# Final MLP down projection reordered by token group, with the last norm and output stores pipelined behind it

A Trainium2 kernel in raw Bass, reviewed for correctness before it was run.

## The reference

~~~python
import math
import jax
import jax.numpy as jnp
from jax import lax
import numpy as np
D_MODEL = 1024
BATCH = 1
SEQ = 1024
DEPTH = 2
DEC_BATCH = 8
DEC_SEQ = 8
PAST_LEN = 8192
PAGE_SIZE = 128
N_EVEN = (DEPTH + 1) // 2
N_ODD = DEPTH // 2
RET_HEADS = 4
RET_DK = D_MODEL // 16
RET_DV = D_MODEL // 8
RET_KEY = RET_HEADS * RET_DK
RET_VALUE = RET_HEADS * RET_DV
RET_CHUNK = 128
ROPE_BASE = 10000.0
LRU_WIDTH = D_MODEL // 2
LRU_BLOCKS = 8
LRU_BLOCK = LRU_WIDTH // LRU_BLOCKS
CONV_W = 4
LRU_C = 8.0
GLA_HEADS = 4
GLA_KEY = D_MODEL // 2
GLA_VALUE = D_MODEL
GLA_DK = GLA_KEY // GLA_HEADS
GLA_DV = GLA_VALUE // GLA_HEADS
GLA_RANK = 16
GLA_TAU = 16.0
GLA_CHUNK = 64
D_FF = 4 * D_MODEL
EPS = 1e-6
EVEN_IN = 2 * RET_KEY + 2 * RET_VALUE + 2 * LRU_WIDTH
EVEN_SPLITS = (RET_KEY, 2 * RET_KEY, 2 * RET_KEY + RET_VALUE, 2 * RET_KEY + 2 * RET_VALUE,
               2 * RET_KEY + 2 * RET_VALUE + LRU_WIDTH)
EVEN_MIX = RET_VALUE + LRU_WIDTH
ODD_IN = 2 * GLA_KEY + 2 * GLA_VALUE + GLA_RANK
ODD_SPLITS = (GLA_KEY, 2 * GLA_KEY, 2 * GLA_KEY + GLA_VALUE, 2 * GLA_KEY + 2 * GLA_VALUE)
kernel_name = 'hybrid_retention_rglru_gla_decode_step'
def rmsnorm(x, g):
    xf = x.astype(jnp.float32)
    y = xf * lax.rsqrt(jnp.mean(xf * xf, axis=-1, keepdims=True) + EPS)
    return (y * g.astype(jnp.float32)).astype(x.dtype)
def head_rms(x):
    return x * lax.rsqrt(jnp.mean(x * x, axis=-1, keepdims=True) + EPS)
def rope(x, pos):
    half = x.shape[-1] // 2
    inv = ROPE_BASE ** (-jnp.arange(half, dtype=jnp.float32) / half)
    ang = pos.astype(jnp.float32)[:, None] * inv[None, :]
    cos = jnp.cos(ang)[None, :, None, :]
    sin = jnp.sin(ang)[None, :, None, :]
    x1, x2 = x[..., :half], x[..., half:]
    return jnp.concatenate([x1 * cos - x2 * sin, x1 * sin + x2 * cos], axis=-1)
def retention_chunked(q, k, v, s0):
    B, T, H, _ = q.shape
    C = math.gcd(T, RET_CHUNK)
    n = T // C
    lg = jnp.log1p(-jnp.exp2(-5.0 - jnp.arange(H, dtype=jnp.float32)))
    idx = jnp.arange(C, dtype=jnp.float32)
    rel = idx[:, None] - idx[None, :]
    decay_mask = jnp.where(rel[None] >= 0, jnp.exp(jnp.maximum(rel, 0.0)[None] * lg[:, None, None]), 0.0)
    q_decay = jnp.exp((idx + 1.0)[:, None] * lg[None, :])
    k_decay = jnp.exp((C - 1.0 - idx)[:, None] * lg[None, :])
    chunk_decay = jnp.exp(C * lg)
    def split(a):
        return a.reshape(B, n, C, H, a.shape[-1]).transpose(1, 0, 2, 3, 4)
    def step(s, blk):
        qc, kc, vc = blk
        scores = jnp.einsum('bihd,bjhd->bhij', qc, kc) * decay_mask[None]
        o = (jnp.einsum('bhij,bjhe->bihe', scores, vc)
             + jnp.einsum('bihd,bhde->bihe', qc * q_decay[None, :, :, None], s))
        s = (s * chunk_decay[None, :, None, None]
             + jnp.einsum('bjhd,bjhe->bhde', kc * k_decay[None, :, :, None], vc))
        return s, o
    s, o = lax.scan(step, s0, (split(q), split(k), split(v)))
    return o.transpose(1, 0, 2, 3, 4).reshape(B, T, H, -1), s
def gla_chunked(q, k, v, log_a, s0):
    B, T, H, _ = q.shape
    C = math.gcd(T, GLA_CHUNK)
    n = T // C
    causal = jnp.tril(jnp.ones((C, C), dtype=bool))
    def split(a):
        return a.reshape(B, n, C, H, a.shape[-1]).transpose(1, 0, 2, 3, 4)
    def step(s, blk):
        qc, kc, vc, gc = blk
        b = jnp.cumsum(gc, axis=1)
        diff = b[:, :, None] - b[:, None, :]
        w = jnp.exp(jnp.where(causal[None, :, :, None, None], diff, -jnp.inf))
        scores = jnp.einsum('bihd,bjhd,bijhd->bhij', qc, kc, w)
        o = (jnp.einsum('bhij,bjhe->bihe', scores, vc)
             + jnp.einsum('bihd,bhde->bihe', qc * jnp.exp(b), s))
        b_last = b[:, -1]
        s = (s * jnp.exp(b_last)[..., None]
             + jnp.einsum('bjhd,bjhe->bhde', kc * jnp.exp(b_last[:, None] - b), vc))
        return s, o
    s, o = lax.scan(step, s0, (split(q), split(k), split(v), split(log_a)))
    return o.transpose(1, 0, 2, 3, 4).reshape(B, T, H, -1), s
def causal_conv(x, buf, w, bias):
    T = x.shape[1]
    full = jnp.concatenate([buf, x], axis=1)
    out = bias[None, None, :] + full[:, 0:T] * w[0]
    for i in range(1, CONV_W):
        out = out + full[:, i:i + T] * w[i]
    return out, full[:, -(CONV_W - 1):]
def rg_lru(x, h0, reset, w_a, b_a, w_i, b_i, lam):
    B, T, W = x.shape
    xb = x.reshape(B, T, LRU_BLOCKS, LRU_BLOCK)
    r = jax.nn.sigmoid(jnp.einsum('btnc,ncd->btnd', xb, w_a.astype(jnp.float32)).reshape(B, T, W) + b_a.astype(jnp.float32))
    i = jax.nn.sigmoid(jnp.einsum('btnc,ncd->btnd', xb, w_i.astype(jnp.float32)).reshape(B, T, W) + b_i.astype(jnp.float32))
    log_a = -LRU_C * r * jax.nn.softplus(-lam.astype(jnp.float32))
    a = jnp.exp(log_a)
    mult = jnp.where(reset[None, :, None], 1.0, jnp.sqrt(-jnp.expm1(2.0 * log_a)))
    b = mult * (i * x)
    b = b.at[:, 0].add(a[:, 0] * h0)
    def combine(lhs, rhs):
        a1, b1 = lhs
        a2, b2 = rhs
        return a1 * a2, a2 * b1 + b2
    _, h = lax.associative_scan(combine, (a, b), axis=1)
    return h, h[:, -1]
def even_mixer(h, pos, ret_s, lru_h, conv_buf, w_in, w_out, conv_w, conv_b, w_a, b_a, w_i, b_i, lam):
    B, T, _ = h.shape
    proj = (h @ w_in).astype(jnp.float32)
    q, k, v, g, xr, xg = jnp.split(proj, EVEN_SPLITS, axis=-1)
    q = rope(q.reshape(B, T, RET_HEADS, RET_DK), pos)
    k = rope(k.reshape(B, T, RET_HEADS, RET_DK), pos) * (RET_DK ** -0.5)
    v = v.reshape(B, T, RET_HEADS, RET_DV)
    ret_o, ret_new = retention_chunked(q, k, v, ret_s.astype(jnp.float32))
    ret_out = jax.nn.silu(g) * head_rms(ret_o).reshape(B, T, RET_VALUE)
    xc, conv_new = causal_conv(xr, conv_buf.astype(jnp.float32), conv_w.astype(jnp.float32), conv_b.astype(jnp.float32))
    hr, lru_new = rg_lru(xc, lru_h.astype(jnp.float32), pos == 0, w_a, b_a, w_i, b_i, lam)
    lru_out = hr * jax.nn.gelu(xg)
    mix = jnp.concatenate([ret_out, lru_out], axis=-1).astype(h.dtype) @ w_out
    return mix, ret_new.astype(ret_s.dtype), lru_new.astype(lru_h.dtype), conv_new.astype(conv_buf.dtype)
def odd_mixer(h, gla_s, w_in, w_gate2, b_gate, norm_w, w_out):
    B, T, _ = h.shape
    proj = (h @ w_in).astype(jnp.float32)
    q, k, v, r, glr = jnp.split(proj, ODD_SPLITS, axis=-1)
    q = q.reshape(B, T, GLA_HEADS, GLA_DK) * (GLA_DK ** -0.5)
    k = k.reshape(B, T, GLA_HEADS, GLA_DK)
    v = v.reshape(B, T, GLA_HEADS, GLA_DV)
    gate_logit = glr @ w_gate2.astype(jnp.float32) + b_gate.astype(jnp.float32)
    log_a = (jax.nn.log_sigmoid(gate_logit) / GLA_TAU).reshape(B, T, GLA_HEADS, GLA_DK)
    o, s_new = gla_chunked(q, k, v, log_a, gla_s.astype(jnp.float32))
    o = head_rms(o) * norm_w.astype(jnp.float32)
    mix = (jax.nn.silu(r) * o.reshape(B, T, GLA_VALUE)).astype(h.dtype) @ w_out
    return mix, s_new.astype(gla_s.dtype)
def trunk(x, pos, ret_s, lru_h, conv_buf, gla_s, norm_mix, norm_mlp, norm_final,
          w_in_even, w_out_even, conv_w, conv_b, lru_w_a, lru_b_a, lru_w_i, lru_b_i, lru_lambda,
          w_in_odd, gla_w_gate2, gla_b_gate, gla_norm, w_out_odd, w_up, w_down):
    rets, lrus, convs, glas = [], [], [], []
    for layer in range(DEPTH):
        h = rmsnorm(x, norm_mix[layer])
        if layer % 2 == 0:
            e = layer // 2
            m, rs, lh, cb = even_mixer(h, pos, ret_s[e], lru_h[e], conv_buf[e], w_in_even[e], w_out_even[e],
                                       conv_w[e], conv_b[e], lru_w_a[e], lru_b_a[e], lru_w_i[e], lru_b_i[e],
                                       lru_lambda[e])
            rets.append(rs)
            lrus.append(lh)
            convs.append(cb)
        else:
            o = layer // 2
            m, gs = odd_mixer(h, gla_s[o], w_in_odd[o], gla_w_gate2[o], gla_b_gate[o], gla_norm[o], w_out_odd[o])
            glas.append(gs)
        x = x + m
        h = rmsnorm(x, norm_mlp[layer])
        x = x + jnp.square(jax.nn.relu(h @ w_up[layer])) @ w_down[layer]
    y = rmsnorm(x, norm_final)
    return y, jnp.stack(rets), jnp.stack(lrus), jnp.stack(convs), jnp.stack(glas)
def setup_inputs(seed: int = 0) -> dict:
    key = jax.random.key(seed)
    ks = jax.random.split(key, 28)
    def nrm(k, shape, scale):
        return jax.random.normal(k, shape, jnp.float32) * scale
    radius = jax.random.uniform(ks[20], (N_EVEN, LRU_WIDTH), jnp.float32, 0.9, 0.999)
    return {
        'x_prompt': nrm(ks[0], (BATCH, SEQ, D_MODEL), 1.0),
        'x_sample': nrm(ks[1], (DEC_BATCH, DEC_SEQ, D_MODEL), 1.0),
        'state_ret': nrm(ks[2], (N_EVEN, DEC_BATCH, RET_HEADS, RET_DK, RET_DV), 0.1),
        'state_lru': nrm(ks[3], (N_EVEN, DEC_BATCH, LRU_WIDTH), 0.5),
        'state_conv': nrm(ks[4], (N_EVEN, DEC_BATCH, CONV_W - 1, LRU_WIDTH), 1.0),
        'state_gla': nrm(ks[5], (N_ODD, DEC_BATCH, GLA_HEADS, GLA_DK, GLA_DV), 0.1),
        'norm_mix': 1.0 + nrm(ks[6], (DEPTH, D_MODEL), 0.02),
        'norm_mlp': 1.0 + nrm(ks[7], (DEPTH, D_MODEL), 0.02),
        'norm_final': 1.0 + nrm(ks[8], (D_MODEL,), 0.02),
        'w_in_even': nrm(ks[9], (N_EVEN, D_MODEL, EVEN_IN), D_MODEL ** -0.5),
        'w_out_even': nrm(ks[10], (N_EVEN, EVEN_MIX, D_MODEL), EVEN_MIX ** -0.5),
        'conv_w': nrm(ks[11], (N_EVEN, CONV_W, LRU_WIDTH), CONV_W ** -0.5),
        'conv_b': nrm(ks[12], (N_EVEN, LRU_WIDTH), 0.02),
        'lru_w_a': nrm(ks[13], (N_EVEN, LRU_BLOCKS, LRU_BLOCK, LRU_BLOCK), LRU_BLOCK ** -0.5),
        'lru_b_a': nrm(ks[14], (N_EVEN, LRU_WIDTH), 0.02),
        'lru_w_i': nrm(ks[15], (N_EVEN, LRU_BLOCKS, LRU_BLOCK, LRU_BLOCK), LRU_BLOCK ** -0.5),
        'lru_b_i': nrm(ks[16], (N_EVEN, LRU_WIDTH), 0.02),
        'lru_lambda': jnp.log(radius) - jnp.log1p(-radius),
        'w_in_odd': nrm(ks[17], (N_ODD, D_MODEL, ODD_IN), D_MODEL ** -0.5),
        'gla_w_gate2': nrm(ks[18], (N_ODD, GLA_RANK, GLA_KEY), GLA_RANK ** -0.5),
        'gla_b_gate': nrm(ks[19], (N_ODD, GLA_KEY), 0.02),
        'gla_norm': 1.0 + nrm(ks[21], (N_ODD, GLA_DV), 0.02),
        'w_out_odd': nrm(ks[22], (N_ODD, GLA_VALUE, D_MODEL), GLA_VALUE ** -0.5),
        'w_up': nrm(ks[23], (DEPTH, D_MODEL, D_FF), D_MODEL ** -0.5),
        'w_down': nrm(ks[24], (DEPTH, D_FF, D_MODEL), 0.5 * D_FF ** -0.5),
    }
def reference(x_prompt, x_sample, state_ret, state_lru, state_conv, state_gla,
              norm_mix, norm_mlp, norm_final, w_in_even, w_out_even, conv_w, conv_b,
              lru_w_a, lru_b_a, lru_w_i, lru_b_i, lru_lambda,
              w_in_odd, gla_w_gate2, gla_b_gate, gla_norm, w_out_odd, w_up, w_down):
    n_p = x_prompt.shape[0]
    dt = x_prompt.dtype
    pos_prompt = jnp.arange(x_prompt.shape[1], dtype=jnp.int32)
    pos_sample = PAST_LEN + jnp.arange(x_sample.shape[1], dtype=jnp.int32)
    ret0 = jnp.zeros((N_EVEN, n_p, RET_HEADS, RET_DK, RET_DV), dt)
    lru0 = jnp.zeros((N_EVEN, n_p, LRU_WIDTH), dt)
    conv0 = jnp.zeros((N_EVEN, n_p, CONV_W - 1, LRU_WIDTH), dt)
    gla0 = jnp.zeros((N_ODD, n_p, GLA_HEADS, GLA_DK, GLA_DV), dt)
    y_prompt, ret_p, lru_p, conv_p, gla_p = trunk(
        x_prompt, pos_prompt, ret0, lru0, conv0, gla0, norm_mix, norm_mlp, norm_final,
        w_in_even, w_out_even, conv_w, conv_b, lru_w_a, lru_b_a, lru_w_i, lru_b_i, lru_lambda,
        w_in_odd, gla_w_gate2, gla_b_gate, gla_norm, w_out_odd, w_up, w_down)
    y_sample, ret_s, lru_s, conv_s, gla_s = trunk(
        x_sample, pos_sample, state_ret, state_lru, state_conv, state_gla, norm_mix, norm_mlp, norm_final,
        w_in_even, w_out_even, conv_w, conv_b, lru_w_a, lru_b_a, lru_w_i, lru_b_i, lru_lambda,
        w_in_odd, gla_w_gate2, gla_b_gate, gla_norm, w_out_odd, w_up, w_down)
    return (y_prompt, y_sample, ret_p, ret_s, lru_p, lru_s, conv_p, conv_s, gla_p, gla_s)
_drawn_inputs = setup_inputs
def setup_inputs(seed=0):
    import zlib
    import numpy as np
    out = dict(_drawn_inputs(seed))
    spreads = {}
    factors = {'norm_mlp': 2.972,
     'norm_final': 2.987,
     'lru_b_a': 8.0,
     'lru_b_i': 7.286,
     'gla_b_gate': 6.762,
     'gla_norm': 6.558}
    for name, (base, spread) in spreads.items():
        noise = np.random.default_rng([zlib.crc32(name.encode()), seed]).standard_normal(out[name].shape)
        drawn = base * np.exp(spread * noise) if base else spread * noise
        out[name] = jnp.asarray(drawn.astype(out[name].dtype))
    for name, factor in factors.items():
        out[name] = (out[name] * factor).astype(out[name].dtype)
    return out
~~~

## The kernel before

This version passed the check below.

Parts that the change does not touch are left out, as marked.

~~~python
from contextlib import ExitStack
import numpy as np
import concourse.bass as bass
from concourse import mybir
ALU = mybir.AluOpType
ACT = mybir.ActivationFunctionType
AX = mybir.AxisListType
F32 = mybir.dt.float32
F32R = mybir.dt.float32r
P = 128
D = 1024
KT = D // P
SEQ = 1024
NS, LS = 8, 8
TS = NS * LS
T = SEQ + TS
PAST = 8192
EPS = 1e-6
GROUPS = [(0, 384), (384, 384), (768, T - 768)]
CH = 128
CHUNKS = [(c * CH, CH) for c in range(SEQ // CH)] + [(SEQ, TS)]
LAST = len(CHUNKS) - 1
RH, RDK, RDV = 4, 64, 128
HALF = RDK // 2
GH, GDK, GDV = 4, 128, 256
LT = 4
LEVELS = 7
SLEVELS = 3
TAU = 16.0
FF = 4 * D
FCH = 4
NFC = FF // (FCH * P)
N_EVEN_IN = 20
N_OUT = 8
N_MLP = 2 * FF // P
N_ODD_IN = 25
B_EVEN_IN = 0
B_EVEN_OUT = B_EVEN_IN + N_EVEN_IN
B_MLP0 = B_EVEN_OUT + N_OUT
B_ODD_IN = B_MLP0 + N_MLP
B_ODD_OUT = B_ODD_IN + N_ODD_IN
B_MLP1 = B_ODD_OUT + N_OUT
N_STEPS = B_MLP1 + N_MLP
MLP_BODY = ([("up", 1, j) for j in range(4)] + [("down", 0, j) for j in range(4)]
            + [("up", 2, j) for j in range(4)] + [("down", 1, j) for j in range(4)])
MLP_HEAD = [("up", 0, j) for j in range(4)]
MLP_TAIL = [("up", 7, j) for j in range(4)] + [("down", 6, j) for j in range(4)] + [("down", 7, j) for j in range(4)]
MLP_TURNS = (NFC - 2) // 2
C_NORM = 0
C_CW = 40
C_CB = 56
C_BA = 60
C_BI = 64
C_LAM = 68
C_BG = 72
C_GN = 76
N_PRM = 78
A_ID, A_MASK, A_MASKS = 0, 128, 640
A_DQ, A_DQS, A_DK, A_DKS = 896, 1024, 1088, 1216
A_HM, A_OH, A_GC = 1280, 1284, 1292
N_CSA = 1294
G_ID, G_MASK = 0, P
G_MASKS = G_MASK + CH + LEVELS * CH // 2
G_OH = G_MASKS + TS + SLEVELS * TS // 2
G_RS = G_OH + NS
N_CSG = G_RS + TS
N_CST = max(N_CSA, N_CSG)
# ... lines 68 to 92 left out
UNITS = odd_units()
UNIT_AT = {u: n for n, u in enumerate(UNITS)}
def odd_schedule():
    S = lambda unit: [("S", UNIT_AT[unit], g) for g in range(3)]
# ... lines 97 to 151 left out
def build(nc, xT, ws, prm_in, csa, csg, cs_in, wla, wli, wg2_in, st_ret, st_lru, st_conv, st_gla,
          yT, retp_o, rets_o, lru_o, conv_o, glap_o, glas_o, x_spill):
    ctx = ExitStack()
    with ctx:
        def sb(name, shape, dt=F32):
            return ctx.enter_context(nc.sbuf_tensor(name, shape, dt))
        def freed(name, shape, dt=F32):
            with nc.sbuf_tensor(name, shape, dt) as t:
                return t
        def sem(name):
            return ctx.enter_context(nc.semaphore(name))
        X = sb("X", [P, 8, T])
        RA0 = freed("RA0", [P, 2, 8, T], F32R)
        GA = freed("GA", [P, 16, T])
        RA1 = sb("RA1", [P, 2, 8, T], F32R)
        EB = freed("EB", [P, 16, T])
        RB = sb("RB", [P, 2, 8, T], F32R)
        WR = sb("WR", [P, 2, 1024])
        WH = sb("WH", [P, 2, 1024], F32R)
        WL = sb("WL", [P, 2, 1024], F32R)
        CST = sb("CST", [P, N_CST])
        RS = sb("RS", [P, T])
        LW = freed("LW", [P, 2, 4, P])
        KV = freed("KV", [P, 768])
        MK = freed("MK", [P, 1024])
        TR = sb("TR", [P, T])
        PRM = sb("PRM", [P, N_PRM])
        ONES = sb("ONES", [P, P])
        ZERO = sb("ZERO", [P, 2])
        EPST = sb("EPST", [P, 2])
        N_SMALL = 3456
        EV = freed("EV", [P, N_SMALL])
        OD = sb("OD", [P, N_SMALL])
        SR = EV[:, 0:256].rearrange("p (a d) -> p a d", a=2)
        SC = EV[:, 256:768]
        KM = [EV[0:TS, 768:1024], EV[0:TS, 1368:1624]]
        SM = EV[:, 1024:1368]
        MIXED = [4, 5, 6, 7, 0, 1, 2, 3]
        PS = ctx.enter_context(nc.psum_tensor("PS", [P, 8, 512], F32))
        SQT = TR[:, :]
        CO = SM[:, 0:108].rearrange("p (f s w) -> p f s w", f=4, s=9)
        LO = SM[:, 108:144].rearrange("p (f s) -> p f s", f=4)
        H0 = SM[:, 144:176].rearrange("p (f s) -> p f s", f=4)
        CV = SM[:, 176:272].rearrange("p (f s w) -> p f s w", f=4, s=8)
        LV = SM[:, 272:336].rearrange("p (v f) -> p v f", f=4)
        TM = SM[:, 336:344]
# ... lines 198 to 246 left out
        RST = [EB[:, 4 + a, 0:NS * P].rearrange("p (b d) -> p b d", b=NS) for a in range(2)]
        def even_tile(u):
            return X[:, u, :] if u < 8 else EB[:, u - 8, :]
        QD = EB[:, 14:16, :].rearrange("p a t -> p (a t)")[:, 0:2048].rearrange("p (c a n) -> p c a n", c=2, a=2)
# ... lines 251 to 253 left out
        GLR = GA[0:16, 6, :]
# ... lines 255 to 269 left out
        GDEC = take(16)
# ... lines 271 to 284 left out
        def halves(ap, v):
            w = ap.rearrange("p (b two n) -> p b two n", two=2, n=1 << v)
            return w[:, :, 0, :], w[:, :, 1, :]
        def turn_and_score(pe, mm, c, ident):
            s, n = CHUNKS[c]
            pe.wait_ge(decay_done, 1)
            pe.wait_ge(psum_free, 6 * 16)
            pe.wait_ge(csa_loaded, 16)
            if c:
# ... lines 294 to 320 left out
        def made(unit):
            return 6 * (B_ODD_IN + UNIT_AT[unit] + 1)
        block = ctx.enter_context(nc.Block())
        @block.sync
        def _(sp):
            def load(n, slot):
                sp.dma_start(WR[:, slot, :], ws[bass.ts(n, P), :]).then_inc(w_loaded[slot], 16)
            load(0, 0)
            load(1, 1)
            with sp.Fori(1, N_STEPS // 2) as i:
                for slot in range(2):
                    sp.wait_ge(w_split, 2 * i + slot - 1)
                    load(2 * i + slot, slot)
            sp.wait_ge(w_split, N_STEPS - 2)
            load(N_STEPS - 1, 0)
            for k in range(KT):
                sp.wait_ge(y_ready, 3 * (k + 1))
                sp.dma_start(yT[k], X[:, k, :]).then_inc(stored, 16)
            sp.wait_ge(stored, 16 * (KT + 3))
            sp.wait_ge(x_spilled, 16)
            sp.wait_ge(rs_stored, 32)
            sp.wait_ge(gp_stored, 16 * GH)
            sp.wait_ge(gsb_stored, 16 * GH)
        @block.gpsimd
        def _(pool):
            def parts(n, half, slot, first):
                pool.wait_ge(w_loaded[slot], 16 * half + 16)
                if not first:
                    pool.wait_ge(gemm_done, 6 * n - 6)
                nc.gpsimd.tensor_tensor(WH[:, slot, :], WR[:, slot, :], ZERO[:, 0:1].to_broadcast([P, 1024]),
                                        ALU.add).then_inc(w_high, 1)
                pool.wait_ge(w_high, n + 1)
                nc.gpsimd.tensor_tensor(WL[:, slot, :], WR[:, slot, :], WH[:, slot, :].bitcast(F32),
                                        ALU.subtract).then_inc(w_split, 1)
            nc.gpsimd.memset(ZERO[:, :], 0.0).then_inc(zero_set, 1)
            pool.wait_ge(zero_set, 1)
            parts(0, 0, 0, True)
            parts(1, 0, 1, True)
            with pool.Fori(1, N_STEPS // 2) as i:
                for slot in range(2):
                    parts(2 * i + slot, i, slot, False)
            parts(N_STEPS - 1, N_STEPS // 2, 0, False)
        @block.tensor
        def _(pe):
            def mm(out, lhsT, rhs, start, stop):
                return nc.tensor.matmul(out, lhsT, rhs, start=start, stop=stop, skip_group_check=True)
            def group(n, slot, g, src, tiles, w0, o=0, two=False, after_two=False, signal=2):
                if g == 0 and o == 0:
                    pe.wait_ge(w_split, n + 1)
                pe.wait_ge(psum_free, bank_free(n, g, o, two, after_two))
                s, size = GROUPS[g]
                out = PS[:, g, 0:size]
                for j, k in enumerate(tiles):
                    wh = WH[:, slot, (w0 + j) * P:(w0 + j + 1) * P]
                    wl = WL[:, slot, (w0 + j) * P:(w0 + j + 1) * P]
                    hi, lo = src[:, 0, k, s:s + size], src[:, 1, k, s:s + size]
                    mm(out, wh, hi, j == 0, False)
                    mm(out, wh, lo, False, False)
                    last = mm(out, wl, hi, False, j == len(tiles) - 1)
                last.then_inc(gemm_done, signal)
            def step(n, slot, src, after_two=False):
                for g in range(3):
                    group(n, slot, g, src, range(KT), 0, after_two=after_two)
            def first_step(n, src, f, norm=None, after_two=False, order=range(KT)):
                slot = n % 2
                pe.wait_ge(w_split, n + 1)
                for at, k in enumerate(order):
                    pe.wait_ge(h_low, 8 * f + at + 1)
                    for g, (s, size) in enumerate(GROUPS):
                        if at == 0 and n:
                            pe.wait_ge(psum_free, bank_free(n, g, 0, False, after_two))
                        out = PS[:, g, 0:size]
                        wh, wl = WH[:, slot, k * P:(k + 1) * P], WL[:, slot, k * P:(k + 1) * P]
# ... lines 394 to 397 left out
                        if at == KT - 1:
                            last.then_inc(gemm_done, 2)
                if norm is not None:
                    rms(norm)
            def rms(r):
                pe.wait_ge(consts_set, 2)
                pe.wait_ge(square_used, 7 * (r + 1))
                for g, (s, size) in enumerate(GROUPS):
                    nc.tensor.matmul(PS[:, 3 + g, 0:size], ONES[:, :], RS[:, s:s + size],
                                     start=True, stop=True).then_inc(ms_done, 1)
            def mlp(n0, layer, parts_of, norm):
                def one(kind, c, j, n, slot, alow, after_two, parts_of=None, norm=None):
                    if kind == "up":
                        if parts_of is not None:
                            first_step(n, RB, parts_of, norm)
                        else:
                            step(n, slot, RB, after_two=after_two)
                        return
                    if j == 0:
                        pe.wait_ge(a_low, alow)
                    for o in range(2):
                        for g in range(3):
                            group(n, slot, g, RA1, [4 * (c % 2) + k for k in range(FCH)], 4 * o,
                                  o=o, two=True, after_two=after_two or j > 0, signal=1)
                for m, (kind, c, j) in enumerate(MLP_HEAD):
                    one(kind, c, j, n0 + m, (n0 + m) % 2, 0, False, parts_of if m == 0 else None,
                        norm if m == 0 else None)
                with pe.Fori(0, MLP_TURNS) as i:
                    for m, (kind, c, j) in enumerate(MLP_BODY):
                        one(kind, c, j, 16 * i + (n0 + 4 + m), (n0 + m) % 2, 24 * i + (96 * layer + 12 * (c + 1)),
                            kind == "up" and j == 0)
                for m, (kind, c, j) in enumerate(MLP_TAIL):
                    one(kind, c, j, n0 + 52 + m, (n0 + m) % 2, 96 * layer + 12 * (c + 1),
                        (kind == "up" and j == 0) or m == 8)
            ident = CST[:, A_ID:A_ID + P]
            for item in even:
                kind = item[0]
                if kind in "GS":
                    u = item[1]
                    if u == 0:
                        first_step(0, RA0, 0, 0)
                    else:
                        for g in (range(3) if kind == "G" else [item[2]]):
                            group(u, u % 2, g, RA0, range(KT), 0)
                elif kind == "GATE":
                    f = item[1]
                    pe.wait_ge(conv_done, f + 1)
                    pe.wait_ge(lw_loaded, 64)
                    for g, (s, size) in enumerate(GROUPS):
                        if f == 0 and g == 0:
                            pe.wait_ge(rs_log, 3)
                        if f or g:
                            pe.wait_ge(gates_read, 2 * (3 * f + g))
                        for w in range(2):
                            nc.tensor.matmul(PS[:, 3 + w, 0:size], LW[:, w, f, :], EB[:, 12 + f, s:s + size],
                                             start=True, stop=True).then_inc(gates_done, 1)
                elif kind == "R1":
                    turn_and_score(pe, mm, item[1], ident)
# ... lines 456 to 461 left out
                elif kind == "R2":
                    c = item[1]
                    pe.wait_ge(kv_copied, 2 * (c + 1))
                    for a in range(2):
                        mm(PS[:, 7 if a == 0 else 3, :], KV[:, 128 * a:128 * (a + 1)], KV[:, 256:768],
                           True, True).then_inc(u_done, 1)
                    pe.wait_ge(sc_masked, c + 1)
                    for h in range(RH):
# ... lines 470 to 472 left out
                elif kind == "RLAST":
# ... lines 474 to 481 left out
                    for b in range(NS):
# ... lines 483 to 495 left out
                        for a in range(2):
                            mm(PS[:, sample_bank(b, a), :], KM[b % 2][:, 128 * a:128 * (a + 1)], KV[0:TS, 256:768],
                               True, True).then_inc(ub_done, 1)
                elif kind == "RNORM":
                    pe.wait_ge(sb_updated, NS)
# ... lines 501 to 516 left out
            for item in odd:
# ... lines 518 to 572 left out
                elif kind == "C2":
# ... lines 574 to 578 left out
                    pe.wait_ge(gn_log, norms_before(h, c))
                    mm(PS[:, 7, 0:256], gKVT[:, 0:128], gKVT[:, 128:384], True, True).then_inc(gu_done, 1)
                    pe.wait_ge(gsc_masked, k + 1)
                    for v in range(2):
# ... lines 583 to 593 left out
                elif kind == "CB":
# ... lines 595 to 607 left out
                    if b == 0:
                        pe.wait_ge(lg_read, logits_before(h, LAST))
                        pe.wait_ge(gn_log, norms_before(h, LAST))
                    mm(PS[:, 7, 0:256], gKM[:, b % 2, :], gKVT[0:TS, 128:384], True, True).then_inc(gu_done, 1)
                elif kind == "GNM":
                    h, g = item[1:]
                    size = GROUPS[g][1]
                    pe.wait_ge(gn_sq, 3 * h + g + 1)
                    pe.wait_ge(gs_updated, updates_by(3 * h + g))
                    for v in range(2):
                        last = mm(PS[:, 7, 0:size], ONES[:, :], gSQ[:, 384 * v:384 * v + size], v == 0, v == 1)
                    last.then_inc(gn_ms, 1)
            for m in range(N_OUT):
                n = B_ODD_OUT + m
                if m == 0:
                    first_step(n, RA1, 4)
                else:
                    step(n, n % 2, RA1)
            mlp(B_MLP1, 1, 5, 3)
            rms(4)
        @block.scalar
        def _(act):
            count = [0]
            def link(ins):
                count[0] += 1
                ins.then_inc(act_step, 1)
                act.wait_ge(act_step, count[0])
            A = nc.scalar.activation
            def high(f, k, dst, gain):
                scale = 1.0 if gain is None else prm(C_NORM + 8 * gain + k)
                A(dst[:, 0, k, :], X[:, k, :], ACT.Copy, scale=scale).then_inc(h_high, 1)
            def square(r, k, SQ):
                if k > 1:
                    act.wait_ge(square_used, 7 * r + k - 1)
                A(RS[:, :] if k == 0 else SQ, X[:, k, :], ACT.Square).then_inc(square_ready, 1)
            def rstd(r):
                act.wait_ge(consts_set, 2)
                for g, (s, size) in enumerate(GROUPS):
                    act.wait_ge(ms_done, 3 * r + g + 1)
                    A(RS[:, s:s + size], PS[:, 3 + g, 0:size], ACT.Ln, bias=EPST[:, 0:1], scale=1.0 / D).then_inc(rs_log, 1)
                act.wait_ge(rs_log, 3 * (r + 1))
                for g in range(3):
                    A(RS[:, grp(g)], RS[:, grp(g)], ACT.Exp, scale=-0.5).then_inc(rs_ready, 1)
            def outputs(n0, f, gain, norm):
                for k in range(KT):
                    act.wait_ge(psum_free, 6 * (n0 + k + 1))
                    high(f, k, RB, gain)
                    square(norm, k, SQT)
                rstd(norm)
            def mlp(n0, layer, f, gain, norm):
                def one(n, v, tile):
                    for g, (s, size) in enumerate(GROUPS):
                        act.wait_ge(psum_free, 6 * n + 2 * (g + 1))
                        A(TR[:, grp(g)], TR[:, grp(g)], ACT.Square).then_inc(sq_done, 1)
                        act.wait_ge(sq_done, v + (g + 1))
                        A(RA1[:, 0, tile, s:s + size], TR[:, grp(g)], ACT.Copy).then_inc(a_high, 1)
                v0 = 96 * layer
                for m, (kind, c, j) in enumerate(MLP_HEAD):
                    one(n0 + m, v0 + 3 * m, 4 * (c % 2) + j)
                with act.Fori(0, MLP_TURNS) as i:
                    for m, (kind, c, j) in enumerate(MLP_BODY):
                        if kind == "up":
                            one(16 * i + (n0 + 4 + m), 24 * i + (v0 + 12 * c + 3 * j), 4 * (c % 2) + j)
                for m, (kind, c, j) in enumerate(MLP_TAIL):
                    if kind == "up":
                        one(n0 + 52 + m, v0 + 12 * c + 3 * j, 4 * (c % 2) + j)
                for k in range(KT):
                    act.wait_ge(psum_free, 6 * (n0 + N_MLP - 4) + 3 * (k + 1))
                    if f is not None:
                        high(f, k, RB, gain)
                    if k == 0:
                        act.wait_ge(a_low, v0 + 96)
                    square(norm, k, SQT)
                rstd(norm)
            act.dma_start(PRM[:, :], prm_in).then_inc(prm_loaded, 16)
            for k in range(KT):
                act.dma_start(X[:, k, :], xT[k]).then_inc(x_loaded[k], 16)
            act.dma_start(CST[:, 0:N_CSA], csa).then_inc(csa_loaded, 16)
            act.dma_start(H0, st_lru).then_inc(small_loaded, 16)
            act.dma_start(CV, st_conv).then_inc(small_loaded, 16)
            act.wait_ge(lw_zero, 1)
            for w, src in enumerate((wla, wli)):
                for half in range(2):
                    act.dma_start(LW[64 * half:64 * (half + 1), w, :, 64 * half:64 * (half + 1)],
                                  src[half]).then_inc(lw_loaded, 16)
            act.wait_ge(prm_loaded, 16)
            for k in range(KT):
                act.wait_ge(x_loaded[k], 16)
                high(0, k, RA0, 0)
                square(0, k, EB[:, 15, :])
            rstd(0)
            link(A(LV[:, 0, :], PRM[:, C_LAM:C_LAM + LT], ACT.Abs))
            link(A(LV[:, 1, :], LV[:, 0, :], ACT.Exp, scale=-1.0))
            A(LV[:, 2, :], LV[:, 1, :], ACT.Ln, bias=EPST[:, 1:2]).then_inc(lam_act, 1)
            for item in even:
                kind = item[0]
                if kind == "GATE":
                    f = item[1]
                    for g, (s, size) in enumerate(GROUPS):
                        for w in range(2):
                            act.wait_ge(gates_done, 2 * (3 * f + g) + w + 1)
                            A(EB[:, 4 + 4 * w + f, s:s + size], PS[:, 3 + w, 0:size], ACT.Sigmoid,
                              bias=prm((C_BA, C_BI)[w] + f)).then_inc(gates_read, 1)
                elif kind == "L1":
                    f = item[1]
# ... lines 713 to 715 left out
                    link(A(X[:, f, :], EB[:, 4 + f, :], ACT.Tanh, scale=LV[:, 8, f:f + 1]))
                    A(EB[:, 4 + f, :], EB[:, 4 + f, :], ACT.Exp, scale=LV[:, 9, f:f + 1]).then_inc(l1_act, 1)
                elif kind == "L2":
                    f = item[1]
                    act.wait_ge(l1_dve, f + 1)
                    A(X[:, f, :], X[:, f, :], ACT.Sqrt).then_inc(sqrt_done, 1)
                    act.wait_ge(psum_free, 6 * 8)
                    A(X[:, 4 + f, :], X[:, 4 + f, :], ACT.Gelu_apprx_tanh).then_inc(gelu_done, 1)
                    if f == LT - 1:
                        act.wait_ge(l2_done, LT)
                        act.dma_start(EB[:, 12:14, :], cs_in).then_inc(cs_loaded, 16)
                        act.dma_start(lru_o, LO).then_inc(stored, 16)
                        act.dma_start(conv_o, CO).then_inc(stored, 16)
                elif kind in ("R1", "RLAST"):
                    c = item[1] if kind == "R1" else LAST
# ... lines 731 to 740 left out
                    if c == LAST:
                        act.wait_ge(psum_free, 6 * B_EVEN_OUT)
                        for h in range(RH):
                            A(EB[:, 8 + h, :], EB[:, 8 + h, :], ACT.Silu).then_inc(silu_done, 1)
# ... lines 745 to 790 left out
            for item in odd:
# ... lines 792 to 799 left out
                elif kind == "DE":
# ... lines 801 to 813 left out
                    act.wait_ge(kdiff_ready, e + 1)
                    A(gKD[e % 2][:, 0:size], gKD[e % 2][:, 0:size], ACT.Exp, scale=1.0 / TAU).then_inc(ke_ready, 1)
                elif kind == "XE":
                    e, v = item[1:]
                    g = e % 3
                    act.wait_ge(d_ready, LEVELS * e + v + 1)
                    left, right = halves(gLV[e % 2][:, v, 0:level_size(g, v)], v)
                    A(left, left, ACT.Exp, scale=1.0 / TAU).then_inc(x_ready, 1)
                    A(right, right, ACT.Exp, scale=-1.0 / TAU).then_inc(x_ready, 1)
                elif kind == "C1":
                    h, c = item[1:]
# ... lines 825 to 851 left out
                elif kind == "GN1":
# ... lines 853 to 857 left out
                    A(gSQ.rearrange("p (v t) -> p v t", v=2)[:, :, 0:size], X[:, 2 * h:2 * h + 2, s:s + size],
                      ACT.Square).then_inc(gn_sq, 1)
                elif kind == "GNM":
                    h, g = item[1:]
                    size = GROUPS[g][1]
                    act.wait_ge(gn_ms, 3 * h + g + 1)
                    A(gSQ[:, 0:size], PS[:, 7, 0:size], ACT.Ln, bias=EPST[:, 0:1], scale=1.0 / GDV).then_inc(gn_log, 1)
                    act.wait_ge(gn_log, 3 * h + g + 1)
                    A(gSQ[:, 0:size], gSQ[:, 0:size], ACT.Exp, scale=-0.5).then_inc(gn_rs, 1)
                elif kind == "S":
                    u, g = item[1:]
                    if UNITS[u][0] == "r":
                        act.wait_ge(psum_free, 6 * (B_ODD_IN + u) + 2 * (g + 1))
                        dst = odd_dst(u, g)
                        A(dst, dst, ACT.Silu).then_inc(r_silu, 1)
            act.wait_ge(gmix_done, 24)
            for k in range(KT):
                act.dma_start(EB[:, k, :], x_spill[:, k, :]).then_inc(xr_loaded[k], 16)
            act.wait_ge(gsb_stored, 16 * GH)
            act.wait_ge(gp_stored, 16 * GH)
            for k in range(KT):
                high(4, k, RA1, None)
            outputs(B_ODD_OUT, 5, 3, 3)
            mlp(B_MLP1, 1, None, None, 4)
        @block.vector
        def _(dve):
            V = nc.vector
            count = [0]
            def step(ins):
                count[0] += 1
                ins.then_inc(dve_step, 1)
            def settle():
                dve.wait_ge(dve_step, count[0])
            def link(ins):
                step(ins)
                settle()
            def low(f, k, dst, gain, at=None):
                dve.wait_ge(h_high, 8 * f + (k if at is None else at) + 1)
                hi = dst[:, 0, k, :].bitcast(F32)
                if gain is None:
                    V.tensor_tensor(dst[:, 1, k, :], X[:, k, :], hi, ALU.subtract).then_inc(h_low, 1)
                else:
                    V.scalar_tensor_tensor(dst[:, 1, k, :], X[:, k, :], prm(C_NORM + 8 * gain + k), hi,
                                           ALU.mult, ALU.subtract).then_inc(h_low, 1)
            def add_square(r, k, SQ):
                if k == 0:
                    return
                dve.wait_ge(square_ready, 8 * r + k + 1)
                if k > 1:
                    dve.wait_ge(square_used, 7 * r + k - 1)
                V.tensor_tensor(RS[:, :], RS[:, :], SQ, ALU.add).then_inc(square_used, 1)
            def project(n, g, dst, norm):
                s, size = GROUPS[g]
                dve.wait_ge(rs_ready, 3 * norm + g + 1)
                dve.wait_ge(gemm_done, 6 * n + 2 * (g + 1))
                V.tensor_tensor(dst, PS[:, g, 0:size], RS[:, s:s + size], ALU.mult).then_inc(psum_free, 2)
            def outputs(n0, turn, f, gain, norm):
                for m in range(N_OUT):
                    dve.wait_ge(xr_loaded[m], 16 * (turn + 1))
                    for g, (s, size) in enumerate(GROUPS):
                        dve.wait_ge(gemm_done, 6 * (n0 + m) + 2 * (g + 1))
                        V.tensor_tensor(X[:, m, s:s + size], PS[:, g, 0:size], EB[:, m, s:s + size],
                                        ALU.add).then_inc(psum_free, 2)
                    if m:
                        low(f, m - 1, RB, gain)
# ... lines 923 to 925 left out
            def mlp(n0, layer, f, gain, norm):
                def up(n, v, tile, first):
                    for g, (s, size) in enumerate(GROUPS):
                        if first:
                            dve.wait_ge(rs_ready, 3 * (norm - 1) + g + 1)
                        dve.wait_ge(gemm_done, 6 * n + 2 * (g + 1))
                        if not (first and layer == 0):
                            dve.wait_ge(a_low, v - 2 + g)
                        V.scalar_tensor_tensor(TR[:, grp(g)], PS[:, g, 0:size], 0.0, RS[:, s:s + size],
                                               ALU.max, ALU.mult).then_inc(psum_free, 2)
                    for g, (s, size) in enumerate(GROUPS):
                        dve.wait_ge(a_high, v + g + 1)
                        V.tensor_tensor(RA1[:, 1, tile, s:s + size], TR[:, grp(g)],
                                        RA1[:, 0, tile, s:s + size].bitcast(F32), ALU.subtract).then_inc(a_low, 1)
                def down(n, j, last=False):
                    for o in range(2):
                        for g, (s, size) in enumerate(GROUPS):
                            dve.wait_ge(gemm_done, 6 * n + 3 * o + g + 1)
                            dve.wait_ge(psum_free, 6 * n - 12)
                            x = X[:, 2 * j + o, s:s + size]
                            V.tensor_tensor(x, PS[:, g, 0:size], x, ALU.add).then_inc(psum_free, 1)
                        k = 2 * j + o
                        if last and k:
                            if f is not None:
                                low(f, k - 1, RB, gain)
                            add_square(norm, k - 1, SQT)
                v0 = 96 * layer
                for m, (kind, c, j) in enumerate(MLP_HEAD):
                    up(n0 + m, v0 + 3 * m, 4 * (c % 2) + j, m == 0)
                with dve.Fori(0, MLP_TURNS) as i:
                    for m, (kind, c, j) in enumerate(MLP_BODY):
                        n = 16 * i + (n0 + 4 + m)
                        if kind == "up":
                            up(n, 24 * i + (v0 + 12 * c + 3 * j), 4 * (c % 2) + j, False)
                        else:
                            down(n, j)
                for m, (kind, c, j) in enumerate(MLP_TAIL):
                    n = n0 + 52 + m
                    if kind == "up":
                        up(n, v0 + 12 * c + 3 * j, 4 * (c % 2) + j, False)
                    else:
                        down(n, j, c == NFC - 1)
                if f is not None:
                    low(f, KT - 1, RB, gain)
                add_square(norm, KT - 1, SQT)
            V.memset(LW[:, :, :, :], 0.0).then_inc(lw_zero, 1)
            V.memset(ONES[:, :], 1.0).then_inc(consts_set, 1)
            V.memset(EPST[:, 0:1], EPS).then_inc(consts_set, 1)
            V.memset(EPST[:, 1:2], 1.0).then_inc(consts_set, 1)
            for k in range(KT):
                low(0, k, RA0, 0)
                add_square(0, k, EB[:, 15, :])
            dve.wait_ge(lam_act, 1)
            lam, e, logw = PRM[:, C_LAM:C_LAM + LT], LV[:, 1, :], LV[:, 2, :]
            link(V.tensor_scalar(LV[:, 3, :], e, 1.0, None, ALU.add))
            link(V.tensor_scalar(LV[:, 3, :], LV[:, 3, :], -1.0, None, ALU.add))
            link(V.tensor_scalar(LV[:, 4, :], LV[:, 3, :], 0.0, None, ALU.is_equal))
            link(V.tensor_tensor(LV[:, 3, :], LV[:, 3, :], LV[:, 4, :], ALU.add))
            link(V.reciprocal(LV[:, 5, :], LV[:, 3, :]))
            link(V.tensor_tensor(LV[:, 6, :], logw, e, ALU.mult))
# ... lines 986 to 1018 left out
            for item in even:
# ... lines 1020 to 1026 left out
                elif kind == "CONV":
                    f = item[1]
                    x, xc = X[:, f, :], EB[:, 12 + f, :]
                    dve.wait_ge(psum_free, 6 * (f + 1))
                    dve.wait_ge(square_used, 7)
                    dve.wait_ge(small_loaded, 32)
                    tap = lambda i: prm(C_CW + 4 * f + i)
# ... lines 1034 to 1158 left out
            for item in odd:
# ... lines 1160 to 1244 left out
                elif kind == "C1":
# ... lines 1246 to 1264 left out
                    V.tensor_reduce(gSC[0:n, 0:n],
                                    MK[0:n, 0:CH * (levels + 1)].rearrange("p (v i) -> p i v", i=CH)[:, 0:n, :], AX.X,
                                    ALU.add).then_inc(gsc_masked, 1)
                elif kind == "C2":
                    h, c = item[1:]
# ... lines 1270 to 1275 left out
                    else:
                        dve.wait_ge(gs_updated, u)
                        dve.wait_ge(e_ready, 4 * (3 * h + c // 3 + 1))
                        V.scalar_tensor_tensor(gST, gST, GDEC[:, c:c + 1], PS[:, 7, 0:256],
                                               ALU.mult, ALU.add).then_inc(gs_updated, 1)
                elif kind in ("CS", "CB"):
                    h = item[1]
# ... lines 1283 to 1288 left out
                    if kind == "CB":
                        dve.wait_ge(gu_done, u + 1)
                        V.scalar_tensor_tensor(gSB[:, b, :], gSB[:, b, :], GDEC[:, 8 + b:9 + b], PS[:, 7, 0:256],
                                               ALU.mult, ALU.add).then_inc(gs_updated, 1)
                elif kind == "GN2":
                    h, g = item[1:]
# ... lines 1295 to 1297 left out
                        last = V.scalar_tensor_tensor(x, x, prm(C_GN + v), gSQ[:, 0:GROUPS[g][1]], ALU.mult, ALU.mult)
                        if v == 0:
                            step(last)
                    settle()
                    last.then_inc(gn_done, 1)
                    dve.wait_ge(gn_done, 3 * h + g + 1)
                elif kind == "GMIX":
                    for j in range(18, 24):
                        gate(j)
            dve.wait_ge(gmix_done, 24)
            for k in range(KT):
                low(4, k, RA1, None)
            dve.wait_ge(h_low, 8 * 5)
            outputs(B_ODD_OUT, 1, 5, 3, 3)
            mlp(B_MLP1, 1, None, None, 4)
            for k in range(KT):
                for g in range(3):
                    dve.wait_ge(rs_ready, 3 * 4 + g + 1)
                    V.scalar_tensor_tensor(X[:, k, grp(g)], X[:, k, grp(g)], prm(C_NORM + 32 + k), RS[:, grp(g)],
                                           ALU.mult, ALU.mult).then_inc(y_ready, 1)
def constants():
    f32 = np.float32
    pos = np.concatenate([np.arange(SEQ), np.tile(PAST + np.arange(LS), NS)]).astype(f32)
    inv = (10000.0 ** (-np.arange(HALF) / HALF)).astype(f32)
    ang = (pos[None, :] * inv[:, None]).astype(f32).astype(np.float64)
    cs = np.stack([np.tile(np.cos(ang), (RH, 1)), np.tile(np.sin(ang), (RH, 1))], 1).astype(f32)
    lg = np.log1p(-np.exp2(-5.0 - np.arange(RH)))
    lg_part = np.repeat(lg, HALF)[:, None]
    i = np.arange(CH)
    ts = np.arange(TS)
    scale = RDK ** -0.5
    a = np.zeros((P, N_CSA))
    a[:, A_ID:A_ID + P] = np.eye(P)
    for h in range(RH):
        a[:, A_MASK + CH * h:A_MASK + CH * (h + 1)] = (scale * np.exp(-(i + 1)[:, None] * lg[h])
# ... lines 1333 to 1360 left out
def weight_stream(w_in_even, w_out_even, w_in_odd, w_out_odd, w_up, w_down):
# ... lines 1362 to 1366 left out
    parts = [tiles_in(np.concatenate([xr, xg, by_half(q), by_half(k), v, g], 1)), tiles_in(w_out_even[0])]
    def mlp(layer):
        up = tiles_in(w_up[layer]).reshape(NFC, FCH, P, D)
        down = w_down[layer].reshape(NFC, FCH, P, FCH, 2, P).transpose(0, 3, 2, 4, 1, 5).reshape(NFC, FCH, P, D)
# ... lines 1371 to 1386 left out
def kernel(**inputs):
# ... lines 1388 to 1413 left out
    args = [nc.dram_tensor(k, v.shape, F32, kind="ExternalInput").ap() for k, v in arrays.items()]
    args += [nc.dram_tensor(k, s, F32, kind="ExternalOutput").ap() for k, s in outs.items()]
    args.append(nc.dram_tensor("x_spill", (P, KT, T), F32, kind="Internal").ap())
# ... lines 1417 to 1428 left out
~~~

## The change

The last four weight steps of the second MLP, the down projection of chunk 7, are run token group by token group instead of output tile by output tile. Their split weights are therefore kept resident in `RB`, which nothing needs once the up projections are done. Each token group's squares, sum, reciprocal root, scaling and store can then overlap the next group's matmuls. Seven PSUM banks rotate for the projection, and bank 7 holds the mean square.

~~~diff
--- before.py
+++ after.py
@@ -332,12 +332,13 @@
                     sp.wait_ge(w_split, 2 * i + slot - 1)
                     load(2 * i + slot, slot)
             sp.wait_ge(w_split, N_STEPS - 2)
             load(N_STEPS - 1, 0)
-            for k in range(KT):
-                sp.wait_ge(y_ready, 3 * (k + 1))
-                sp.dma_start(yT[k], X[:, k, :]).then_inc(stored, 16)
-            sp.wait_ge(stored, 16 * (KT + 3))
+            for g in range(3):
+                for k in range(KT):
+                    sp.wait_ge(y_ready, KT * g + k + 1)
+                    sp.dma_start(yT[k, :, grp(g)], X[:, k, grp(g)]).then_inc(stored, 16)
+            sp.wait_ge(stored, 16 * (3 * KT + 3))
             sp.wait_ge(x_spilled, 16)
             sp.wait_ge(rs_stored, 32)
             sp.wait_ge(gp_stored, 16 * GH)
             sp.wait_ge(gsb_stored, 16 * GH)
@@ -355,12 +356,21 @@
             nc.gpsimd.memset(ZERO[:, :], 0.0).then_inc(zero_set, 1)
             pool.wait_ge(zero_set, 1)
             parts(0, 0, 0, True)
             parts(1, 0, 1, True)
-            with pool.Fori(1, N_STEPS // 2) as i:
+            with pool.Fori(1, (N_STEPS - 4) // 2) as i:
                 for slot in range(2):
                     parts(2 * i + slot, i, slot, False)
-            parts(N_STEPS - 1, N_STEPS // 2, 0, False)
+            parts(N_STEPS - 5, (N_STEPS - 5) // 2, 0, False)
+            pool.wait_ge(gemm_done, 6 * (B_MLP1 + 56))
+            for j in range(4):
+                n = N_STEPS - 4 + j
+                pool.wait_ge(w_loaded[n % 2], 16 * (n // 2) + 16)
+                nc.gpsimd.tensor_tensor(RB[:, 0, j, 0:1024], WR[:, n % 2, :], ZERO[:, 0:1].to_broadcast([P, 1024]),
+                                        ALU.add).then_inc(w_high, 1)
+                pool.wait_ge(w_high, n + 1)
+                nc.gpsimd.tensor_tensor(RB[:, 1, j, 0:1024], WR[:, n % 2, :], RB[:, 0, j, 0:1024].bitcast(F32),
+                                        ALU.subtract).then_inc(w_split, 1)
         @block.tensor
         def _(pe):
             def mm(out, lhsT, rhs, start, stop):
                 return nc.tensor.matmul(out, lhsT, rhs, start=start, stop=stop, skip_group_check=True)
@@ -425,11 +435,41 @@
                 with pe.Fori(0, MLP_TURNS) as i:
                     for m, (kind, c, j) in enumerate(MLP_BODY):
                         one(kind, c, j, 16 * i + (n0 + 4 + m), (n0 + m) % 2, 24 * i + (96 * layer + 12 * (c + 1)),
                             kind == "up" and j == 0)
-                for m, (kind, c, j) in enumerate(MLP_TAIL):
+                for m, (kind, c, j) in enumerate(MLP_TAIL if layer == 0 else MLP_TAIL[:8]):
                     one(kind, c, j, n0 + 52 + m, (n0 + m) % 2, 96 * layer + 12 * (c + 1),
                         (kind == "up" and j == 0) or m == 8)
+            def last_down(n0):
+                pe.wait_ge(a_low, 96 + 96)
+                for g, (s, size) in enumerate(GROUPS):
+                    for m in range(KT):
+                        q = KT * g + m
+                        if g == 0 and m % 2 == 0:
+                            pe.wait_ge(w_split, n0 + 60 + m // 2 + 1)
+                        if q < 3:
+                            pe.wait_ge(psum_free, 6 * (n0 + 60) - 2 + q)
+                        elif q >= 7:
+                            pe.wait_ge(psum_free, 6 * (n0 + 60) + q - 6)
+                        out = PS[:, q % 7, 0:size]
+                        for k in range(FCH):
+                            at = (4 * (m % 2) + k) * P
+                            wh, wl = RB[:, 0, m // 2, at:at + P], RB[:, 1, m // 2, at:at + P]
+                            hi, lo = RA1[:, 0, 4 + k, s:s + size], RA1[:, 1, 4 + k, s:s + size]
+                            mm(out, wh, hi, k == 0, False)
+                            mm(out, wh, lo, False, False)
+                            last = mm(out, wl, hi, False, k == FCH - 1)
+                        last.then_inc(gemm_done, 1)
+                        if g and m == 1:
+                            last_rms(g - 1)
+                last_rms(2)
+            def last_rms(g):
+                s, size = GROUPS[g]
+                pe.wait_ge(square_used, 7 * 4 + 7 * (g + 1))
+                if g:
+                    pe.wait_ge(rs_log, 3 * 4 + g)
+                nc.tensor.matmul(PS[:, 7, 0:size], ONES[:, :], RS[:, s:s + size],
+                                 start=True, stop=True).then_inc(ms_done, 1)
             ident = CST[:, A_ID:A_ID + P]
             for item in even:
                 kind = item[0]
                 if kind in "GS":
@@ -623,9 +663,9 @@
                     first_step(n, RA1, 4)
                 else:
                     step(n, n % 2, RA1)
             mlp(B_MLP1, 1, 5, 3)
-            rms(4)
+            last_down(B_MLP1)
         @block.scalar
         def _(act):
             count = [0]
             def link(ins):
@@ -670,16 +710,43 @@
                             one(16 * i + (n0 + 4 + m), 24 * i + (v0 + 12 * c + 3 * j), 4 * (c % 2) + j)
                 for m, (kind, c, j) in enumerate(MLP_TAIL):
                     if kind == "up":
                         one(n0 + 52 + m, v0 + 12 * c + 3 * j, 4 * (c % 2) + j)
+                if f is None:
+                    return
                 for k in range(KT):
                     act.wait_ge(psum_free, 6 * (n0 + N_MLP - 4) + 3 * (k + 1))
-                    if f is not None:
-                        high(f, k, RB, gain)
+                    high(f, k, RB, gain)
                     if k == 0:
                         act.wait_ge(a_low, v0 + 96)
                     square(norm, k, SQT)
                 rstd(norm)
+            def last_squares(n0, g, ms):
+                s, size = GROUPS[g]
+                for m in ms:
+                    act.wait_ge(psum_free, 6 * (n0 + 60) + KT * g + m + 1)
+                    if g == 0 and m == 0:
+                        act.wait_ge(a_low, 96 + 96)
+                    if m > 2:
+                        act.wait_ge(square_used, 7 * 4 + 7 * g + m - 2)
+                    elif m and g:
+                        act.wait_ge(square_used, 7 * 4 + 7 * g)
+                    dst = RS[:, grp(g)] if m == 0 else TR[:, 384 * (m % 2):384 * (m % 2) + size]
+                    A(dst, X[:, m, grp(g)], ACT.Square).then_inc(square_ready, 1)
+            def last_rstd(g):
+                s, size = GROUPS[g]
+                act.wait_ge(ms_done, 3 * 4 + g + 1)
+                A(RS[:, grp(g)], PS[:, 7, 0:size], ACT.Ln, bias=EPST[:, 0:1], scale=1.0 / D).then_inc(rs_log, 1)
+                act.wait_ge(rs_log, 3 * 4 + g + 1)
+                A(RS[:, grp(g)], RS[:, grp(g)], ACT.Exp, scale=-0.5).then_inc(rs_ready, 1)
+            def last_norm(n0):
+                last_squares(n0, 0, range(KT))
+                for g in (1, 2):
+                    last_squares(n0, g, range(3))
+                    last_rstd(g - 1)
+                    last_squares(n0, g, range(3, KT))
+                nc.scalar.preload_act_table(ACT.Ln)
+                last_rstd(2)
             act.dma_start(PRM[:, :], prm_in).then_inc(prm_loaded, 16)
             for k in range(KT):
                 act.dma_start(X[:, k, :], xT[k]).then_inc(x_loaded[k], 16)
             act.dma_start(CST[:, 0:N_CSA], csa).then_inc(csa_loaded, 16)
@@ -878,8 +945,9 @@
             for k in range(KT):
                 high(4, k, RA1, None)
             outputs(B_ODD_OUT, 5, 3, 3)
             mlp(B_MLP1, 1, None, None, 4)
+            last_norm(B_MLP1)
         @block.vector
         def _(dve):
             V = nc.vector
             count = [0]
@@ -958,17 +1026,45 @@
                         if kind == "up":
                             up(n, 24 * i + (v0 + 12 * c + 3 * j), 4 * (c % 2) + j, False)
                         else:
                             down(n, j)
-                for m, (kind, c, j) in enumerate(MLP_TAIL):
+                for m, (kind, c, j) in enumerate(MLP_TAIL if f is not None else MLP_TAIL[:8]):
                     n = n0 + 52 + m
                     if kind == "up":
                         up(n, v0 + 12 * c + 3 * j, 4 * (c % 2) + j, False)
                     else:
                         down(n, j, c == NFC - 1)
                 if f is not None:
                     low(f, KT - 1, RB, gain)
-                add_square(norm, KT - 1, SQT)
+                    add_square(norm, KT - 1, SQT)
+            def last_add(g, m):
+                s, size = GROUPS[g]
+                dve.wait_ge(square_ready, 8 * 4 + KT * g + m + 1)
+                if m > 1:
+                    dve.wait_ge(square_used, 7 * 4 + 7 * g + m - 1)
+                V.tensor_tensor(RS[:, grp(g)], RS[:, grp(g)], TR[:, 384 * (m % 2):384 * (m % 2) + size],
+                                ALU.add).then_inc(square_used, 1)
+            def scale_out(g, k):
+                dve.wait_ge(rs_ready, 3 * 4 + g + 1)
+                V.scalar_tensor_tensor(X[:, k, grp(g)], X[:, k, grp(g)], prm(C_NORM + 32 + k), RS[:, grp(g)],
+                                       ALU.mult, ALU.mult).then_inc(y_ready, 1)
+            def last_down(n0):
+                for g, (s, size) in enumerate(GROUPS):
+                    for m in range(KT):
+                        q = KT * g + m
+                        dve.wait_ge(gemm_done, 6 * (n0 + 60) + q + 1)
+                        if q == 0:
+                            dve.wait_ge(psum_free, 6 * (n0 + 60))
+                        V.tensor_tensor(X[:, m, grp(g)], PS[:, q % 7, 0:size], X[:, m, grp(g)],
+                                        ALU.add).then_inc(psum_free, 1)
+                        if m > 1:
+                            last_add(g, m - 1)
+                        if g and 3 <= m < 7:
+                            scale_out(g - 1, 2 * (m - 3))
+                            scale_out(g - 1, 2 * (m - 3) + 1)
+                    last_add(g, KT - 1)
+                for k in range(KT):
+                    scale_out(2, k)
             V.memset(LW[:, :, :, :], 0.0).then_inc(lw_zero, 1)
             V.memset(ONES[:, :], 1.0).then_inc(consts_set, 1)
             V.memset(EPST[:, 0:1], EPS).then_inc(consts_set, 1)
             V.memset(EPST[:, 1:2], 1.0).then_inc(consts_set, 1)
@@ -1309,13 +1405,9 @@
                 low(4, k, RA1, None)
             dve.wait_ge(h_low, 8 * 5)
             outputs(B_ODD_OUT, 1, 5, 3, 3)
             mlp(B_MLP1, 1, None, None, 4)
-            for k in range(KT):
-                for g in range(3):
-                    dve.wait_ge(rs_ready, 3 * 4 + g + 1)
-                    V.scalar_tensor_tensor(X[:, k, grp(g)], X[:, k, grp(g)], prm(C_NORM + 32 + k), RS[:, grp(g)],
-                                           ALU.mult, ALU.mult).then_inc(y_ready, 1)
+            last_down(B_MLP1)
 def constants():
     f32 = np.float32
     pos = np.concatenate([np.arange(SEQ), np.tile(PAST + np.arange(LS), NS)]).astype(f32)
     inv = (10000.0 ** (-np.arange(HALF) / HALF)).astype(f32)
~~~

## The check

The check is the build for the chip, then a run in the instruction-level simulator with its race detector on. The run must end, and the outputs must be finite and agree with the reference within bounds. The ways it can end:

A. it passes
B. a data race: two accesses to the same memory (SBUF, PSUM or DRAM) that nothing orders, a PSUM bank conflict among them
C. a semaphore race: a wait that different increments can meet, or an increment or clear that is not ordered with a wait and can change what the wait sees
D. deadlock or hang: instructions wait on each other for ever, whether the build finds the cycle, the simulator stops, or the run times out
E. NaN or inf turns up in an output or on the way
F. wrong values: finite, but they differ from the reference by more than the check allows
G. a read of memory that was never written or still holds another tile's data, or an access out of bounds
H. the build refuses the kernel: no space, an operand or instruction that the hardware rules do not allow, or a check of the builder such as low-precision accumulation
I. the chip stops the program with an error

## The review, before the run

Constants: `N_STEPS` = 189 and `B_MLP1` = 125. The rewritten steps are 185 to 188, which is `n0 + 60` to `n0 + 63`.

**Weight stream.**
- `pool.Fori(1, (N_STEPS - 4) // 2)` runs i = 1..91, steps 2..183. `parts(184, 92, 0, False)` follows, then n = 185..188. No step is skipped or repeated.
- `w_high` and `w_split` still end at 189. The `w_loaded` thresholds `16 * (n // 2) + 16` match the load order.
- Loads 187 and 188 wait for `w_split` 186 and 187, so the `WR` slot they overwrite has been split.

**`RB` reuse.**
- `RB` shares bytes with `EB`, and is the source of the up projections until step 180.
- Pool waits for `gemm_done` 6·181, and `parts(184)` has already waited for 6·183. Every up projection has read `RB` by then.
- The `EB` residual loads were consumed before MLP1 began.
- The tensor engine waits for `n0 + 60 + m // 2 + 1` before reading row `m // 2`. Rows are 1088 wide and 1024 are written and read.

**Weight indexing.** The down layout is output pair, row, o, k, column. Tile m is therefore in step `m // 2` at `(4 * (m % 2) + k) * P`. The activations are at `4 + k` because chunk 7 is odd. `a_low` 192 is the full count.

**PSUM banks.**
- For q < 3 the wait `6 * (n0 + 60) - 2 + q` is the o = 1 evacuation of bank q in step 184.
- Banks 3 to 5 were last read by the fourth norm's Ln. That is ordered through `rs_ready`, the up evacuations and `psum_free`. Banks 6 and 7 were retired with the odd mixer.
- For q ≥ 7 the wait `6 * (n0 + 60) + q - 6` is exactly the evacuation of q − 7.
- Each bank holds one group at a time, so `k == 0` as start is safe. The Trainium skill's "PSUM — Partial Sum Buffer" says a start clears the written bits of the whole bank.
- Bank 7 is rewritten only after `rs_log` reaches 12 + g, the previous group's Ln.

**Squares and `RS`.**
- Four norms leave `square_ready` = 32, `square_used` = 28, and `ms_done`, `rs_log` and `rs_ready` = 12. All new thresholds start there.
- The two `TR` halves alternate on m. For m > 2 the scalar engine waits for add m − 2, the last reader of that half. In later groups, m = 1 and 2 wait for all seven earlier adds.
- Group 0 waits for `a_low` 192 before its first write to `TR`.
- Square 0 writes `RS[:, grp(g)]` after a `psum_free` count that covers every up projection's read of `RS`.

**`X` in place.**
- The q = 0 wait on `psum_free` covers all chunk 6 writes.
- `scale_out(g - 1, …)` follows `rs_ready`. The vector engine has also waited for every square of that group, so neither an evacuation nor a square is in flight.

**Deadlock.** This interleaving deserves the least trust, so it was walked.
- The tensor engine stops after q = 9 for `square_used` 35. The vector engine reaches that using q = 0..7 only.
- At q = 11 the vector engine waits for `rs_ready` 13. The scalar engine needs squares (1, 0..2), hence evacuations 8..10 and `square_used` 35. It also needs `ms_done` 13, issued after q = 9. Add (1, 2) needs only square (1, 2), which precedes the root.
- Group 2 repeats this at q = 17 and q = 19 with 42, 14 and 14. The tail needs 49 and `rs_log` 14. No cycle appears.

**Stores.** `y_ready` rises once per `scale_out` in (g, k) order, matching `KT * g + k + 1`. There are 24 stores plus three earlier ones, and the wait is `16 * (3 * KT + 3)`. Column slices are disjoint from later writes.

**Consistency.** The tensor engine shortens the tail for layer 1; the vector and scalar engines key on `f is None`, the same call. The sums and the Ln/Exp root keep their arithmetic.

**Remaining doubt.** `preload_act_table(ACT.Ln)` is a call that the visible code uses nowhere else. `grp` is defined in hidden lines, but two engine bodies already use it, so its scope should reach the sync body.

Chances: A 87%, B 3%, C 2%, D 2%, E 1%, F 2%, G 0.5%, H 2%, I 0.5%.

Forecast: A

## The result

The version passed the check. It also gave the right result on a Trainium2 chip.

## Which parts matter

Each of these was run through the same check:

- the change without its part at lines 970 to 1317 (from `add_square(norm, KT - 1, SQT)`) of the kernel before: deadlocked ("DeadlockException: Deadlock detected! / simulate(): machine quiescent with 40 timeline(s) still parked — deadlock: /   core 0 I-11856: parked on DeviceAcquire { device: Engine { engine: PE, component: WAIT_STAGE }, role: OTHER, parts: DeviceParts { mask: 65535, mode: 0 } }")

## Why

The rewritten steps are 185 to 188: `B_MLP1` is 125 and `n0 + 60` is 185. `psum_free` stands at 6·185 = 1110 when step 184 has been evacuated. The evacuations of the rewritten steps count up from there.

**The vector part is needed.** The run without lines 970 to 1317 deadlocked. In that version the vector stream still stops its tail at `MLP_TAIL[:8]`, but it has no `last_down`.
- Tensor stream: q = 0 to 6 come first and can pass. Then q = 7 waits in `pe.wait_ge(psum_free, 6 * (n0 + 60) + q - 6)` for 1111.
- Scalar stream: the first square, after its tail, waits for 1111 too, so `square_ready` stays at 32.
- Vector stream: after the eight tail steps, the old `add_square(norm, KT - 1, SQT)` waits for `square_ready` 8·4 + 8 = 40. No evacuation follows that could raise `psum_free`.

The tool line prints one parked timeline, the `PE` engine at `WAIT_STAGE`. This fits, though it does not say which trip that instruction is.

**Bank rotation.** Group q uses bank `q % 7`. For q ≥ 7 the threshold is exactly the evacuation of q − 7. For q < 3 it is the second-half evacuation of bank q in step 184. At q = 7 a threshold one lower would let the matmul overwrite bank 0 with nothing ordering the evacuation of q = 0 before it (not run). Bank 7 is outside the rotation, and `pe.wait_ge(rs_log, 3 * 4 + g)` keeps a new mean square behind the previous Ln.

**Interleaving.** In the vector stream, at g ≥ 1, the evacuation of m = 3 and `last_add(g, 2)` stand before the first `scale_out(g - 1, …)`, which waits for `rs_ready`. In the scalar stream `last_squares(n0, g, range(3))` stands before `last_rstd(g - 1)`. Those squares need the evacuations of m = 0 to 2 and, for m = 1 and 2, `square_used` 28 + 7g; the vector engine makes all of these before that `scale_out`. In the tensor stream `last_rms(g - 1)` stands after m = 1 and needs the seven adds of the previous group, which the vector engine makes before it starts group g.

Had the scalar range been `range(5)`, the square of m = 4 would need the evacuation of m = 4. That evacuation stands in the vector stream after the `scale_out` at m = 3. The vector engine would wait for a root that the scalar engine holds behind that square, and neither would move (not run).

**Scratch halves.** `TR` serves squares m and m + 2 from one half. For m > 2, `square_used` of 28 + 7g + m − 2 covers the add that last read the half. For m = 1 and 2 of a later group, 28 + 7g covers all earlier adds. For group 0, `a_low` 192 covers the activations' use of `TR`.

**Same-engine sums.** Each add after a group's first reads the `RS` that the previous add wrote. `dve.wait_ge(square_used, 7 * 4 + 7 * g + m - 1)` orders them. Without it the read would rest on program order, which the Trainium skill's page "VectorE: DVE Perf Modes" calls unsafe between consecutive instructions, as the adds of m = 6 and m = 7 are (not run).

**Weights in `RB`.** The last up projection is step 180. `pool.wait_ge(gemm_done, 6 * (B_MLP1 + 56))` waits for 6·181, so it has been read. The wait in `parts(184, …)`, for 6·183, already covers this, so the new line is a second guard.

**Not settled.** Only one part was left out in a run. Each other wait is argued from counts, and the pass does not show that every one is necessary. Nothing shown says whether the change is faster, or what `preload_act_table` gains.

## On a chip

A simulator pass leaves open how the engines' real timing treats the shared PSUM banks and buffers; the Trainium skill's page "PSUM — Partial Sum Buffer" says two engines on one bank and quadrant raise an error there rather than being arbitrated. The result shown answers this for the run that was made: the version also gave the right result on a Trainium2 chip. Its speed there is not shown.

## The review in hindsight

The forecast was right. The step that decided it was the walk through the three streams under "Deadlock": "At q = 11 the vector engine waits for `rs_ready` 13", followed by what that root needs, each item placed before the waiter. The bank counts, "exactly the evacuation of q − 7", closed the other large risk with numbers.

The consistency line also mattered. It checked that the tensor, vector and scalar engines drop the old last steps together. The run without the vector part shows what happens when one engine drops them and does not take up the new work.

One check is missing from the write-up. The chain of adds into `RS` on the vector engine depends on its own `square_used` wait in `last_add`, and the review does not mention that wait. The line is present and its count is right, so the forecast does not change.

The doubts left at the end, the unfamiliar `preload_act_table` call and the scope of `grp`, were kept small, and the pass closes both.

## What to carry to other kernels

When the last steps of a pipeline move into new per-engine functions, check that every engine both drops the old steps and takes up the new ones: the run that left out the vector engine's share of the new work ended in deadlock. Write down each semaphore's value at the hand-over and recompute every new threshold from it. Where engines interleave two groups, list what each wait needs and check that the stream that supplies it does not hold it behind something that needs the waiter. Count the waits of an engine on its own results too, since program order on the vector engine does not make a read after a write safe.
